# A change to a kernel

A Trainium2 kernel in raw Bass. Each change is traced through the code before it is run; then its result is given, and at the end why.

## The inputs

From the reference program:

~~~python
D_MODEL = 1024
BATCH = 1
SEQ = 256
DEPTH = 2
D_MIX = D_MODEL
HG_WIDTH = D_MIX // 2
HG_HEAD_DIM = 128
HG_HEADS = HG_WIDTH // HG_HEAD_DIM
HG_CHUNK = 64
NSA_WIDTH = D_MIX - HG_WIDTH
NSA_HEAD_DIM = 64
NSA_HEADS = NSA_WIDTH // NSA_HEAD_DIM
NSA_KV_GROUPS = 2
NSA_HPG = NSA_HEADS // NSA_KV_GROUPS
CMP_BLOCK = 32
CMP_STRIDE = 16
CMP_HIDDEN = 128
SLC_BLOCK = 64
SLC_TOPK = 16
SLC_LOCAL = 2
WINDOW = 512
Q_BLOCK = 64
N_BUCKETS = 32
MAX_DISTANCE = 128
D_FF = ((8 * D_MODEL // 3 + 255) // 256) * 256
ALPHA = (2.0 * DEPTH) ** 0.25
BETA = (8.0 * DEPTH) ** -0.25
KV_W = NSA_KV_GROUPS * NSA_HEAD_DIM
SPLIT_SIZES = (HG_WIDTH, HG_WIDTH, HG_WIDTH, HG_WIDTH, NSA_WIDTH, KV_W, KV_W, KV_W, KV_W, KV_W, KV_W, 3 * NSA_HEADS)
D_IN = sum(SPLIT_SIZES)
NEG = -1e30
BIG = 1e9
PLE_DIM = 256
Q_BLOCK_2 = 128
EPS = 1e-6
MLA_HEADS = 8
MLA_Q_RANK = 256
MLA_KV_RANK = 128
MLA_NOPE = 64
MLA_ROPE = 32
MLA_V = 64
ROPE_THETA = 10000.0
DIFF_HEADS = 4
DIFF_QK = 64
DIFF_V = 128
def setup_inputs(seed=0):
    out = dict(first_inputs(seed))
    for name, value in second_inputs(seed + 1).items():
        if name != "x":
            out[name + "_2"] = value
    return out
def setup_inputs(seed=0):
    import zlib
    import numpy as np
    out = dict(_drawn_inputs(seed))
    spreads = {}
    factors = {'hg_lb_param': 3.218,
     'hg_norm_w': 8.0,
     'cmp_pos_k': 8.0,
     'cmp_pos_v': 8.0,
     'rel_bias': 6.722,
     'g_q_lora_2': 8.0,
     'g_kv_lora_2': 7.511,
     'g_mla_q_2': 8.0,
     'g_mla_k_2': 8.0,
     'lam_q2_2': 6.424,
     'lam_k2_2': 3.379,
     'g_win_q_2': 7.715,
     'g_win_k_2': 8.0,
     'conv_b_2': 4.36,
     'g_ple_in_2': 5.563}
    for name, (base, spread) in spreads.items():
        noise = np.random.default_rng([zlib.crc32(name.encode()), seed]).standard_normal(out[name].shape)
        drawn = base * np.exp(spread * noise) if base else spread * noise
        out[name] = jnp.asarray(drawn.astype(out[name].dtype))
    for name, factor in factors.items():
        out[name] = (out[name] * factor).astype(out[name].dtype)
    return out
~~~

## The kernel

This version passes the check below. Parts that the changes do not touch are left out, as marked.

~~~python
from contextlib import ExitStack
import numpy as np
import concourse.bass as bass
from concourse import mybir
F32 = mybir.dt.float32
F32R = mybir.dt.float32r
ACT = mybir.ActivationFunctionType
ALU = mybir.AluOpType
AX = mybir.AxisListType
P = 128
S = 256
T = S // P
D = 1024
KT = D // P
FF = 2816
FT = FF // P
L = 2
HD = 4
NEG = -1e30
ALPHA = (2.0 * L) ** 0.25
# ... lines 21 to 41 left out
def ffn_order():
    order = []
    for i in range(FT):
# ... lines 45 to 47 left out
    return order + [f"down{FT - 1}"]
# ... lines 49 to 56 left out
def banks1():
# ... lines 58 to 81 left out
    work("lna0", "lna1", "lna2", "lna3", "yt0", "yt1", "yt2", "yt3", *[f"gu{i}" for i in range(FT)])
# ... lines 83 to 85 left out
def banks2():
# ... lines 87 to 116 left out
    work("yt0", "yt1", "yt2", "yt3", *[f"gu{i}" for i in range(FT)])
    out.extend([("down0", 0), ("down1", 2)])
    work("zt0", "zt1", "zt2", "zt3")
# ... lines 120 to 123 left out
class Layer:
    def __init__(self, block, reg):
        self.block, self.reg = block, reg
class Count:
    def __init__(self, sem, per_layer, before=0):
        self.sem, self.per, self.before = sem, per_layer, before
        self.seen = [0, 0]
    def __call__(self, at, n):
        base = self.before + (L * self.per[0] if at.block else 0)
        if self.per[at.block] == 0:
            return self.sem, base + n
        return self.sem, at.reg * self.per[at.block] + (base + n)
class Banks:
# ... lines 137 to 149 left out
    def bank(self, at, name):
        return self.use[at.block][name][0]
    def value(self, at, name, plus):
        bank, k = self.use[at.block][name]
        before = L * self.per[0][bank] if at.block else 0
        return at.reg * self.per[at.block][bank] + (before + k + plus)
# ... lines 156 to 159 left out
    def read(self, at, name):
        return self.free_sem[self.bank(at, name)], self.value(at, name, 2)
# ... lines 162 to 164 left out
        return self.free_sem[self.bank(at, name)], 1
PER_LAYER = dict(
    act_step=(10, 25), dve_step=(33, 86), pool_step=(0, 2),
    x_hi=(10, 20), x_ready=(4, 6), mean=(4, 0), rstd=(4, 0),
    blocks_ready=(1, 0), blocks_hi=(1, 0), blocks_lo=(1, 0), hid_bias=(1, 0), hid_ready=(1, 0),
    lb_diff=(1, 0), lb_exp=(1, 0), soft=(1, 0), sig_in=(3, 0), sig=(3, 0),
    decay_in=(9, 0), decay=(8, 0), q_decay=(8, 0), k_decay=(8, 0), pv_done=(9, 0),
    ho_squared=(1, 0), ho_rstd=(2, 0), ho_done=(1, 0), ho_hi=(1, 0), ho_lo=(1, 0),
# ... lines 173 to 179 stand in the diff
    mla_roped=(0, 1), od_squared=(0, 1), od_rstd=(0, 1), sink_in=(0, 1), sink_exp=(0, 1), o3_ready=(0, 1),
    gate_sig=(0, 8), merge_ready=(0, 8), merge_hi=(0, 8), merge_lo=(0, 8), conv_ready=(0, 22),
    ple_sig=(0, 4), ple_done=(0, 4),
)
LO = [("dve", 0, 5), ("dve", 1, 5), ("pool", 0, 2), ("dve", 2, 5), ("dve", 3, 5), ("pool", 1, 2), ("dve", 4, 5)]
CONSTS = dict(ident=(0, 128), level=(128, 448), valid=(576, 32), own_head=(608, 8), row=(616, 512))
N_CONST = 616 + 512
PARAM1 = dict(lbp=(0, 8), layer=(8, 1), gnorm=(9, 1), pos=(10, 32), w2k=(42, 64), w2v=(106, 64))
# ... lines 188 to 191 left out
N_PARAM2 = 578
def program(nc, stream, x_in, consts_in, onehot_in, rb_in, flip_in, param1_in, rows1_in,
            pos_in, freq_in, band_in, param2_in, rows2_in, pe_in, out):
    ctx = ExitStack()
    base_units = [0, L * N1]
    n_units = [N1, N2]
    total_units = L * (N1 + N2)
    with ctx:
        top = [nc.sbuf_base + (-nc.sbuf_base) % 32]
        def sb(name, shape, dtype=F32, at=None):
            size = 4 * int(np.prod(shape[1:]))
            if at is None:
                at = top[0]
                top[0] += size + (-size) % 32
            assert at + size <= nc.sbuf_usable_end, (name, at + size)
            return nc.alloc_sbuf_tensor_at(name, shape, dtype, offset=at)
        def sem(name):
            return ctx.enter_context(nc.semaphore(name))
# ... lines 210 to 217 left out
        ones = sb("ones", [P, P])
        mean_ones = sb("mean_ones", [P, P])
        eps5 = sb("eps5", [P, 1])
        eps6 = sb("eps6", [P, 1])
        stat = sb("stat", [P, 64])
        o_base = top[0]
        o_t_hi = sb("o_t_hi", [P, 12, S], F32R)
        o_t_lo = sb("o_t_lo", [P, 12, S], F32R)
# ... lines 226 to 231 stand in the diff
        bias = sb("bias", [P, NH, 384])
        bias_c = sb("bias_c", [P, T, NH, 16])
        one = 4 * D
        hgrn = top[0]
        hq = sb("hq", [P, HD, S])
        log_f = sb("log_f", [P, HD, S])
        hk = sb("hk", [P, HD, S])
        hv = sb("hv", [P, T, 512])
# ... lines 240 to 261 left out
        blocks_hi, blocks_lo = blocks_hl[:, :, :, 0, :], blocks_hl[:, :, :, 1, :]
        z = sb("z", [P, 4, 384], at=hgrn)
        p_t = sb("p_t", [P, 2, 384], at=hgrn + 2 * one)
        no = sb("no", [P, T, 512], at=hgrn + 5 * one)
        no2 = sb("no2", [P, 512], at=hgrn + 6 * one)
        junk = sb("junk", [P, D], at=hgrn + 4 * one)
        gs = sb("gs", [P, 2, S], at=hgrn + 3 * one)
        hs = sb("hs", [P, 2, S], at=hgrn + 3 * one + one // 2)
# ... lines 270 to 276 stand in the diff
        y = sb("y", [P, T, D])
        top[0] = y_at
        o3 = sb("o3", [P, T, 3 * 512])
        gl_at = top[0]
        gl = sb("gl", [P, 24, S])
        z_at = top[0]
        z2 = sb("z2", [P, 4, 512])
        sq2 = sb("sq2", [P, T, 512])
# ... lines 285 to 305 left out
        pe_t = sb("pe_t", [P, 2, S], at=dv_at)
        pe_hi = sb("pe_hi", [P, 2, S], F32R, at=dv_at + one // 2)
        pe_lo = sb("pe_lo", [P, 2, S], F32R, at=dv_at + one)
# ... lines 309 to 333 left out
        def par2(name):
            a, n = PARAM2[name]
            return param2[:, a:a + n]
        ident = const("ident")
        banks = Banks([sem(f"bank_full{b}") for b in range(8)], [sem(f"bank_free{b}") for b in range(8)],
                      [banks1(), banks2()])
# ... lines 340 to 342 left out
        before = dict(unit_begun=RING, x_ready=2, lo_dve=RING - 2, lo_pool=3)
        c = {}
        for name, per in PER_LAYER.items():
            c[name] = Count(sem(name), per, before.get(name, 0))
        unit_begun = Count(sem("unit_begun"), (N1, N2), RING)
        hi_done = Count(sem("hi_done"), (N1, N2))
        lo_dve = Count(sem("lo_dve"), (N1 // RING * 5, N2 // RING * 5), 5)
        lo_pool = Count(sem("lo_pool"), (N1 // RING * 2, N2 // RING * 2), 2)
        x_hi, x_ready = c["x_hi"], c["x_ready"]
        setup_pe, setup_dve, setup_pool = sem("setup_pe"), sem("setup_dve"), sem("setup_pool")
# ... lines 353 to 361 stand in the diff
                for g in range(2):
                    src = b[64 * g:64 * g + 64, two]
                    dst = blocks[64 * two:64 * two + 64, kv, :, 16 * g:16 * g + 15]
                    for half in range(2):
                        yield dst[:, 8 * half:8 * half + 8, :], src[:, :, half:half + 15]
        def read_p(eng, at, i):
            eng.wait_ge(*banks.full(at, f"p{i}"))
            if i >= 2:
# ... lines 370 to 377 left out
            else:
                ins = eng.activation(target, source, ACT.Copy)
# ... lines 380 to 386 left out
        def read_p2(eng, at, i):
# ... lines 388 to 393 left out
            else:
                ins = eng.activation(target, source, ACT.Copy)
            ins.then_inc(*banks.frees(at, f"p{i}"))
        def read_mt(eng, at, n):
# ... lines 398 to 402 left out
            else:
                ins = eng.activation(target, source, ACT.Copy)
# ... lines 405 to 412 left out
        class Step:
            def __init__(self, eng, count):
                self.eng, self.count, self.n = eng, count, 0
                self.block = 0
# ... lines 417 to 422 left out
            def end(self, name):
                want = PER_LAYER[name][self.at.block]
                if self.n != want:
                    print("STEPS", name, self.at.block, self.n, "table has", want)
        block = ctx.enter_context(nc.Block())
        @block.sync
        def _(sp):
            sp.dma_start(x[:], x_in.rearrange("(t p) d -> p t d", p=P)).then_inc(x_in_sem, 16)
            sp.dma_start(consts[:], consts_in).then_inc(consts_in_sem, 16)
# ... lines 432 to 437 stand in the diff
            with sp.Fori(0, (total_units + RING) // RING) as r:
                for i in range(RING):
                    engine, rank, per_round = LO[i]
                    sp.wait_ge((lo_pool if engine == "pool" else lo_dve).sem, r * per_round + (rank + 1))
                    sp.dma_start(raw[:, i, :], stream[bass.ds(r * RING + i, 1)].rearrange("a p n -> (a p) n")
                                 ).then_inc(raw_full[i], 16)
# ... lines 444 to 449 stand in the diff
            def start(self, at):
                self.at, self.next = at, RING - 1
            def prefetch(self, at):
                self.at, self.next = at, 0
                self.upto(RING - 1)
            def upto(self, end):
                for u in range(self.next, end):
                    i = u % RING
                    if self.part == "hi":
                        self.eng.wait_ge(*unit_landed(self.at, u))
                        self.eng.wait_ge(*unit_begun(self.at, u - RING + 2))
                        self.eng.activation(w_hi[:, i, :], raw[:, i, :], ACT.Copy).then_inc(hi_done.sem, 1)
                    elif LO[i][0] == self.part:
                        self.eng.wait_ge(*hi_done(self.at, u + 1))
                        self.eng.tensor_tensor(w_lo[:, i, :], raw[:, i, :], w_hi[:, i, :].bitcast(F32),
                                               ALU.subtract).then_inc(
# ... lines 466 to 469 left out
        def unit_landed(at, u):
            rounds = base_units[at.block] // RING + u // RING + 1
            return raw_full[u % RING], at.reg * (16 * (n_units[at.block] // RING)) + 16 * rounds
        @block.tensor
        def _(pe):
            def use_unit(at, u):
                pe.wait_ge(*lo_taken(at, u))
            def feature_major(at, u, target, hi, lo, kts, begin=True, w0=0, k0=0, arrive=None):
# ... lines 478 to 480 left out
                for kt in range(kts):
                    if arrive and kt % 2 == 0:
                        pe.wait_ge(*banks.read(at, f"{arrive}{kt // 2}"))
                    w = slice(w0 + kt * P, w0 + (kt + 1) * P)
# ... lines 485 to 520 left out
            def feed_forward(at, uid, hidden_hi, hidden_lo):
                for i in range(FT + 1):
                    if i < FT:
# ... lines 524 to 530 left out
                    if i >= 1:
# ... lines 532 to 536 left out
                        ends = token_major(at, uid[f"down{k}"], wide(0), hidden_hi, hidden_lo, k % 2, 1, D, k == 0, k == FT - 1)
                ends[0].then_inc(*banks.fills(at, "down0"))
                ends[1].then_inc(*banks.fills(at, "down1"))
            def first_block(at):
                uid = place(UNITS1)
                for j in range(4):
                    if j == 0:
                        pe.wait_ge(*x_ready(at, 0))
# ... lines 545 to 554 left out
                for kv in range(2):
                    for half in range(2):
                        u = uid[f"w1{'kv'[kv]}{half}"]
                        use_unit(at, u)
                        for j in range(8):
                            w = slice(j * P, (j + 1) * P)
# ... lines 561 to 680 left out
                def nsa_weigh(i):
# ... lines 682 to 689 left out
                    o = slice(h * 64, h * 64 + 64)
# ... lines 691 to 730 left out
                pe.wait_ge(*params(at))
                add_rows(at, ["lna0", "lna1", "lna2", "lna3"], 0)
                for j in range(4):
                    if j == 0:
                        pe.wait_ge(*x_ready(at, 2))
# ... lines 736 to 738 left out
            def second_block(at):
# ... lines 740 to 753 left out
                def heads_turned(name, n, slot, first, blocks_k):
                    pe.wait_ge(*banks.free(at, name))
                    pe.wait_ge(*c["head_ready"](at, n))
                    b = bank[banks.bank(at, name)]
                    for k in range(blocks_k):
                        for t in range(T):
                            mm = pe.transpose(b[:, k * S + t * P:k * S + (t + 1) * P],
                                              qn[:, slot, t, (first + k) * P:(first + k + 1) * P], ident)
# ... lines 762 to 768 stand in the diff
                    transposed(at, f"xt{j}", lambda k, t: y[:, t, (2 * j + k) * P:(2 * j + k + 1) * P])
                pe.wait_ge(*params(at))
                add_rows(at, ["gp0", "gp1"], 0, rows2)
                pe.wait_ge(*banks.free(at, "c"))
                feed([f"c{k}" for k in range(4)], x_t_hi, x_t_lo, pair_of(0, 416), 2, 416, ["c"],
                     arrive="xt")
                pe.wait_ge(*banks.free(at, "dq"))
                feed([f"dq{k}" for k in range(4)], x_t_hi, x_t_lo, pair_of(2, 512), 2, 512, ["dq"])
# ... lines 777 to 807 left out
                def scores2(i):
# ... lines 809 to 819 left out
                    if i < WIN:
                        rows_of = slice(64 * (i % 2), 64 * (i % 2) + 64)
                        q, k = dq_t[rows_of, i // 2, :], dk_t[rows_of, i // 2, :]
                    elif i < MLA:
                        rows_of = slice(64 * (h // 4), 64 * (h // 4) + 64)
# ... lines 825 to 838 left out
                def weigh2(i):
# ... lines 840 to 845 left out
                    for t in range(T):
                        for kk in range(T):
                            if i < WIN:
                                v, o = dv[:, kk, (i % 4) * P:(i % 4 + 1) * P], slice((i % 4) * P, (i % 4 + 1) * P)
                            elif i < MLA:
                                v, o = sv[:, kk, 64 * (h // 4):64 * (h // 4) + 64], slice(64 * h, 64 * h + 64)
                            else:
                                v, o = mv[:, kk, h, :], slice(64 * h, 64 * h + 64)
# ... lines 854 to 925 left out
            with pe.Fori(0, L) as l:
                first_block(Layer(0, l))
            with pe.Fori(0, L) as l:
                second_block(Layer(1, l))
        @block.scalar
        def _(act):
            step = Step(act, c["act_step"])
            split = Splitter(act, "hi")
            def load_params(at):
                act.wait_ge(*x_ready(at, 0))
                act.dma_start(param1[:], param1_in[bass.ds(at.reg, 1)].rearrange("a p n -> (a p) n")
                              ).then_inc(params_loaded.sem, 16)
                act.dma_start(rows1[:], rows1_in[bass.ds(at.reg, 1)].rearrange("a p n -> (a p) n")
                              ).then_inc(params_loaded.sem, 16)
            def round_bank(at, name, target, n):
                act.wait_ge(*banks.full(at, name))
                act.activation(target, bank[banks.bank(at, name)][:, 0:n], ACT.Copy).then_inc(x_hi.sem, 1)
            def read_bank(at, name, target, source, func=ACT.Copy):
# ... lines 944 to 954 left out
            def first_block(at):
# ... lines 956 to 961 left out
                act.wait_ge(*params(at))
                split.ahead(uid["kc"])
                act.wait_ge(*banks.full(at, "kc"))
                for n, (dst, src) in enumerate(block_copies("kc", 0)):
                    ins = act.activation(dst, src, ACT.Copy)
                ins.then_inc(*banks.frees(at, "kc"))
                split.ahead(uid["vc"])
                for h in range(4):
                    split.ahead(uid[f"hg{h}"])
                    read_bank(at, f"hg{h}", hg[:, h, :], lambda b: b[:, 0:S], ACT.Silu)
                    if h == 0:
# ... lines 973 to 975 left out
                        act.activation(blocks_hi, blocks[:], ACT.Copy).then_inc(c["blocks_hi"].sem, 1)
# ... lines 977 to 1036 left out
                for i in range(2 * NH + LAG1):
# ... lines 1038 to 1043 left out
                    if i == 2:
                        act.wait_ge(*c["ho_done"](at, 1))
                        act.activation(o_t_hi[:, 0:4, :], t1[:], ACT.Copy).then_inc(c["ho_hi"].sem, 1)
                    if i >= LAG1 and (i - LAG1) % 2 == 0:
                        read_p(act, at, i - LAG1)
                for j in range(2):
                    round_bank(at, f"nt{j}", o_t_hi[:, 4 + 2 * j:6 + 2 * j, :], 512)
                split.ahead(uid["wo7"])
# ... lines 1052 to 1058 stand in the diff
                                   ).then_inc(c["gate_silu"].sem, 1)
                    act.wait_ge(*banks.read(at, f"gu{i}"))
                    if i >= 2:
                        act.wait_ge(*unit_begun(at, uid[f"down{i - 2}"] + 2))
                    act.activation(hs_hi[:, i % 2, :], hs[:, i % 2, :], ACT.Copy).then_inc(c["h_hi"].sem, 1)
                split.ahead(N1 - 1)
# ... lines 1065 to 1078 stand in the diff
                    step(act.activation(sq2[:].rearrange("p t n -> p (t n)"), x[:, t, :], ACT.Square,
                                        accum_out=stat[:, 4 + t:5 + t]))
                    step(act.activation(stat[:, 6 + t:7 + t], stat[:, 4 + t:5 + t], ACT.Ln, bias=eps6[:],
                                        scale=1.0 / D))
                    act.activation(stat[:, 8 + t:9 + t], stat[:, 6 + t:7 + t], ACT.Exp, scale=-0.5
                                   ).then_inc(c["x_rstd"].sem, 1)
            def round_gained(at, name, target, gain, kts=2):
                act.wait_ge(*banks.full(at, name))
                for k in range(kts):
                    ins = act.activation(target[:, k, :], bank[banks.bank(at, name)][:, k * S:(k + 1) * S], ACT.Copy,
# ... lines 1089 to 1101 left out
                step(act.activation(v, v, ACT.Ln, bias=eps6[:], scale=scale))
                act.activation(v, v, ACT.Exp, scale=-0.5).then_inc(c["head_rstd"].sem, 1)
            def read_heads(at, name, target, gain):
                act.wait_ge(*banks.full(at, name))
                n = target.shape[1] * S if len(target.shape) == 3 else S
                act.activation(target, bank[banks.bank(at, name)][:, 0:n], ACT.Copy, scale=gain
                               ).then_inc(*banks.frees(at, name))
            def second_block(at):
# ... lines 1110 to 1120 stand in the diff
                for t in range(T):
                    act.wait_ge(*banks.full(at, f"pp{t}"))
                    for h in range(2):
                        ins = act.activation(e[:, t, h * 512:h * 512 + 512], bank[2 * t + h][:], ACT.Copy)
                    ins.then_inc(*banks.frees(at, f"pp{t}"))
                for j in range(4):
                    round_gained(at, f"xt{j}", x_t_hi[:, 2 * j:2 * j + 2, :],
                                 lambda k: par2("g_mix")[:, 2 * j + k:2 * j + k + 1])
# ... lines 1129 to 1133 left out
                act.activation(stat[:, 18:20], stat[:, 16:18], ACT.Exp, scale=-0.5).then_inc(c["ple_rstd"].sem, 2)
                split.ahead(uid["c3"])
                act.wait_ge(*banks.full(at, "c"))
                for t in range(T):
# ... lines 1138 to 1140 left out
                    step(act.activation(kr[:, t, :], bank[t][:, 384:416], ACT.Copy))
# ... lines 1142 to 1152 left out
                act.wait_ge(*c["gains_ready"](at, 1))
# ... lines 1154 to 1156 left out
                for t in range(T):
                    ins = act.activation(dv[:, t, :], bank[2 + t][:], ACT.Copy)
# ... lines 1159 to 1165 left out
                for t in range(T):
                    act.activation(sv[:, t, :], bank[2 + t][:, P:2 * P], ACT.Copy)
# ... lines 1168 to 1172 left out
                for h in range(2):
                    ins = act.activation(qk[:, 0, 4 * h:4 * h + 4, :].rearrange("p n d -> p (n d)"),
                                         bank[h][:, 0:384], ACT.Copy)
# ... lines 1176 to 1179 left out
                for h in range(2):
                    b = bank[h][:].rearrange("p (n two d) -> p n two d", two=2, d=64)
                    act.activation(qk[:, 0, 8 + 4 * h:12 + 4 * h, 0:64], b[:, :, 0, :], ACT.Copy)
                    ins = act.activation(mv[:, 0, 4 * h:4 * h + 4, :], b[:, :, 1, :], ACT.Copy)
                ins.then_inc(*banks.frees(at, "ukv0"))
                act.activation(qk[:, 0, 8:16, 64:96], kr[:, 0, :].unsqueeze(1).broadcast_to([P, 8, 32]), ACT.Copy
# ... lines 1186 to 1228 left out
                for m in range(8):
                    if m >= 2:
                        act.activation(gl[:, 3 * m:3 * m + 3, :], gl[:, 3 * m:3 * m + 3, :], ACT.Sigmoid
                                       ).then_inc(c["gate_sig"].sem, 1)
                    split.ahead(uid[f"br{(3 * m + 2) // 2}"])
                    act.wait_ge(*c["merge_ready"](at, m + 1))
                    act.activation(x_t_hi[:, m, :], merged[:, m % 2, :], ACT.Copy).then_inc(c["merge_hi"].sem, 1)
                split.ahead(uid["wo7"])
                act.preload_act_table_set("natural_log_exp_and_others")
                rms_stats(at, 1)
# ... lines 1239 to 1245 stand in the diff
                    act.wait_ge(*banks.read(at, f"gu{i}"))
                    if i >= 2:
                        act.wait_ge(*unit_begun(at, uid[f"down{i - 2}"] + 2))
                    act.activation(hs2_hi[:, i % 2, :], hs2[:, i % 2, :], ACT.Copy).then_inc(c["h_hi"].sem, 1)
                split.ahead(uid[f"down{FT - 1}"])
                act.preload_act_table_set("natural_log_exp_and_others")
                rms_stats(at, 2)
# ... lines 1253 to 1258 stand in the diff
                        act.wait_ge(*banks.full(at, f"pg{n // 2}"))
                    if n >= 2:
                        act.wait_ge(*c["ple_done"](at, n - 1))
                    act.activation(ple[:, n % 2, :], bank[n][:], ACT.Sigmoid).then_inc(c["ple_sig"].sem, 1)
                step.end("act_step")
            act.wait_ge(table_dve, 1)
            for t in range(T):
                ins = act.activation(dist[:, t, :], pos_f[:, 0:S], ACT.Abs, scale=-1.0, bias=pos_f[:, S + t:S + t + 1])
# ... lines 1267 to 1272 left out
            for (c0, n, first) in ((0, P, P), (P, S, 0)):
                act.dma_start(bias_r[:, :, c0:c0 + n],
                              bass.AP(rev_dram.tensor, first, [[1, P], [384, NH], [1, n]])).then_inc(bias_loaded, 16)
            act.wait_ge(setup_pool, POOL_SETUP)
            split.prefetch(Layer(0, 0))
            with act.Fori(0, L) as l:
                first_block(Layer(0, l))
            with act.Fori(0, L) as l:
                second_block(Layer(1, l))
        @block.vector
        def _(dve):
            step = Step(dve, c["dve_step"])
            split = Splitter(dve, "dve")
            def rest_of_bank(at, name, hi_count, hi, target):
                dve.wait_ge(*x_hi(at, hi_count))
                dve.tensor_tensor(target, bank[banks.bank(at, name)][:].rearrange("p (k s) -> p k s", s=S),
                                  hi.bitcast(F32), ALU.subtract).then_inc(*banks.frees(at, name))
            def layer_norm(at, which, sums, rows):
# ... lines 1291 to 1303 left out
                for t in range(T):
# ... lines 1305 to 1317 left out
                    for h in range(2):
# ... lines 1319 to 1324 left out
                        elif h == 1:
                            ins.then_inc(x_ready.sem, 1)
                dve.wait_ge(*x_ready(at, which * T + T))
                dve.nop().then_inc(*banks.frees(at, f"{rows}3"))
            def first_block(at):
# ... lines 1330 to 1334 left out
                dve.wait_ge(*params(at))
# ... lines 1336 to 1339 left out
                dve.tensor_tensor(lbc[:, 20:24], a0, m, ALU.subtract)
                dve.tensor_tensor(lbc[:, 24:28], a1, m, ALU.subtract).then_inc(c["lb_diff"].sem, 1)
# ... lines 1342 to 1350 left out
                dve.tensor_tensor(blocks_lo, blocks[:], blocks_hi.bitcast(F32), ALU.subtract
# ... lines 1352 to 1367 left out
                step(dve.tensor_tensor(lb, lb, lbc[:, 20:24], ALU.subtract))
                step(dve.tensor_scalar(lb, lb, par1("layer"), None, ALU.mult))
# ... lines 1370 to 1383 left out
                dve.scalar_tensor_tensor(log_f[:], log_f[:], 0.0, t1[:], ALU.min, ALU.subtract
# ... lines 1385 to 1419 left out
                def decays(n):
# ... lines 1421 to 1423 left out
                    if n == 0:
                        v = e.rearrange("p (h t s) -> p h t s", h=HD, t=T)
                        b = log_f[:].rearrange("p h (t s) -> p h t s", t=T)
                        dve.tensor_tensor(v[:, :, 0, :], b[:, :, 0, P - 1:P].broadcast_to([P, HD, P]), b[:, :, 0, :],
                                          ALU.subtract)
                        dve.tensor_copy(v[:, :, 1, :], b[:, :, 1, :]).then_inc(c["decay_in"].sem, 1)
                    else:
# ... lines 1431 to 1434 left out
                        dve.tensor_tensor(v[:, :, 0, :], ref, b[:, :, 0, :], ALU.subtract)
                        dve.tensor_tensor(v[:, :, 1, :], b[:, :, 1, :], ref, ALU.subtract
# ... lines 1437 to 1491 left out
                dve.tensor_tensor(zc3, zc3, mc.unsqueeze(2).broadcast_to([P, 16, 16]), ALU.subtract
# ... lines 1493 to 1509 left out
                for i in range(2 * NH + LAG1):
# ... lines 1511 to 1530 left out
                    if i == 3:
                        dve.wait_ge(*c["ho_hi"](at, 1))
                        dve.tensor_tensor(o_t_lo[:, 0:4, :], t1[:], o_t_hi[:, 0:4, :].bitcast(F32), ALU.subtract
# ... lines 1534 to 1565 left out
                    if t == 0:
                        step(ins)
                ins.then_inc(c["no_ready"].sem, 1)
                dve.nop().then_inc(*banks.frees(at, "ow"))
                for j in range(2):
                    rest_of_bank(at, f"nt{j}", 5 + j, o_t_hi[:, 4 + 2 * j:6 + 2 * j, :], o_t_lo[:, 4 + 2 * j:6 + 2 * j, :])
                split.ahead(uid["wo7"])
                layer_norm(at, 0, "mix", "lna")
# ... lines 1574 to 1579 stand in the diff
                        dve.wait_ge(*c["h_hi"](at, i - 1))
                    dve.tensor_tensor(hs[:, i % 2, :], gs[:, i % 2, :], bank[banks.bank(at, f"gu{i}")][:, S:2 * S], ALU.mult
                                      ).then_inc(*banks.frees(at, f"gu{i}"))
                    dve.wait_ge(*c["h_hi"](at, i + 1))
                    dve.tensor_tensor(hs_lo[:, i % 2, :], hs[:, i % 2, :], hs_hi[:, i % 2, :].bitcast(F32), ALU.subtract
                                      ).then_inc(c["h_lo"].sem, 1)
                split.ahead(N1 - 1)
                layer_norm(at, 1, "down", "lnb")
                step.end("dve_step")
            def rms_apply(at, which):
                for t in range(T):
                    dve.wait_ge(*c["x_rstd"](at, 2 * which + t + 1))
                    dve.tensor_scalar(y[:, t, :], x[:, t, :], stat[:, 8 + t:9 + t], None, ALU.mult
                                      ).then_inc(c["y_ready"].sem, 1)
            def rest_gained(at, name, hi_count, hi, target, gain, kts=2):
                dve.wait_ge(*x_hi(at, hi_count))
                for k in range(kts):
# ... lines 1597 to 1602 stand in the diff
                                  sq2[:, :, 0:64 * heads].rearrange("p t (h d) -> p t h d", d=64), AX.X, ALU.add
                                  ).then_inc(c["head_ms"].sem, 1)
            def head_scale(at, name, n, heads, b0, slot):
                dve.wait_ge(*c["head_rstd"](at, n))
                r = head_ms[:, 0:T * heads].rearrange("p (t h) -> p t h", t=T)
                for t in range(T):
                    ins = dve.tensor_tensor(qn[:, slot, t, 0:64 * heads].rearrange("p (h d) -> p h d", d=64),
                                            bank[b0 + t][:, 0:64 * heads].rearrange("p (h d) -> p h d", d=64),
# ... lines 1611 to 1618 left out
            def weighted(target, b0, r, heads):
                for t in range(T):
                    ins = dve.tensor_tensor(target(t).rearrange("p (h d) -> p h d", h=heads),
                                            bank[b0 + t][:].rearrange("p (h d) -> p h d", h=heads),
                                            r[:, :, t].unsqueeze(2).broadcast_to([P, heads, 512 // heads]), ALU.mult)
                return ins
            def second_block(at):
                uid = place(UNITS2)
# ... lines 1627 to 1635 stand in the diff
                                  ).then_inc(c["lam_sums"].sem, 1)
                dve.tensor_scalar(par2("g_dq"), par2("g_dq"), 0.125, None, ALU.mult)
                dve.tensor_scalar(par2("g_sq"), par2("g_sq"), 0.125, None, ALU.mult)
                dve.tensor_scalar(par2("g_do"), par2("g_do"), par2("lam_init")[:, 1:2], None, ALU.mult
                                  ).then_inc(c["gains_ready"].sem, 1)
                dve.wait_ge(*c["lam_exp"](at, 1))
                step(dve.tensor_tensor(lam[:, 2:3], lam[:, 1:2], lam[:, 0:1], ALU.subtract))
                step(dve.tensor_tensor(lam[:, 2:3], lam[:, 2:3], par2("lam_init")[:, 0:1], ALU.subtract))
# ... lines 1644 to 1647 left out
                dve.wait_ge(*c["ple_rstd"](at, 2))
# ... lines 1649 to 1671 left out
                dve.wait_ge(*c["gains_ready"](at, 1))
# ... lines 1673 to 1697 left out
                for i in range(ITEMS + 2):
# ... lines 1699 to 1726 left out
                    if i == 7:
# ... lines 1728 to 1736 left out
                        dve.tensor_tensor(x1, x1, a2, ALU.subtract)
# ... lines 1738 to 1793 left out
                for m in range(8):
# ... lines 1795 to 1810 left out
                    dve.tensor_tensor(x_t_lo[:, m, :], v, x_t_hi[:, m, :].bitcast(F32), ALU.subtract
                                      ).then_inc(c["merge_lo"].sem, 1)
                split.ahead(uid["wo7"])
                def add_to_x(name, which):
                    for t in range(T):
                        dve.wait_ge(*banks.full(at, f"{name}{t}"))
                        for h in range(2):
                            v = x[:, t, h * 512:h * 512 + 512]
                            ins = dve.tensor_tensor(v, v, bank[2 * t + h][:], ALU.add)
                        ins.then_inc(x_ready.sem, 1)
                        dve.wait_ge(*x_ready(at, 2 * which + t + 1))
                        dve.nop().then_inc(*banks.frees(at, f"{name}{t}"))
                add_to_x("wo", 0)
                rms_apply(at, 1)
                for j in range(4):
# ... lines 1826 to 1831 stand in the diff
                        dve.wait_ge(*c["gate_silu"](at, i - 1))
                    g, v, w = bank[banks.bank(at, f"gu{i}")][:, 0:S], cv[:, i % 2, :], par2("conv")[:, 3 * i:3 * i + 3]
                    step(dve.tensor_scalar(v, g, w[:, 1:2], par2("conv_b")[:, i:i + 1], ALU.mult, ALU.add))
                    step(dve.scalar_tensor_tensor(v[:, 1:S], g[:, 0:S - 1], w[:, 0:1], v[:, 1:S], ALU.mult, ALU.add))
                    dve.scalar_tensor_tensor(v[:, 0:S - 1], g[:, 1:S], w[:, 2:3], v[:, 0:S - 1], ALU.mult, ALU.add
                                             ).then_inc(c["conv_ready"].sem, 1)
                    dve.wait_ge(*c["gate_silu"](at, i + 1))
                    if i >= 2:
# ... lines 1840 to 1843 left out
                    dve.tensor_tensor(hs2_lo[:, i % 2, :], hs2[:, i % 2, :], hs2_hi[:, i % 2, :].bitcast(F32), ALU.subtract
                                      ).then_inc(c["h_lo"].sem, 1)
                split.ahead(uid[f"down{FT - 1}"])
# ... lines 1847 to 1852 left out
                for n in range(4):
# ... lines 1854 to 1860 left out
                    if h:
                        dve.wait_ge(*c["ple_done"](at, n + 1))
                        dve.nop().then_inc(x_ready.sem, 1)
# ... lines 1864 to 1900 left out
            with dve.Fori(0, L) as l:
                first_block(Layer(0, l))
            with dve.Fori(0, L) as l:
                second_block(Layer(1, l))
        @block.gpsimd
        def _(pool):
# ... lines 1907 to 1964 left out
            pool.nop().then_inc(x_ready.sem, 2)
            split.prefetch(Layer(0, 0))
            with pool.Fori(0, L) as l:
                first_block(Layer(0, l))
            with pool.Fori(0, L) as l:
                second_block(Layer(1, l))
def columns(w):
    k, n = w.shape
    return w.reshape(k // P, P, n // P, P).transpose(2, 1, 0, 3).reshape(n // P, P, k)
def rows(w, kts):
    k, n = w.shape
    tiles = w.reshape(k // P, P, n)
    out = []
    for i in range(0, k // P, kts):
        part = tiles[i:i + kts]
        part = part.transpose(1, 0, 2).reshape(P, -1)
        out.append(np.concatenate([part, np.zeros((P, UNIT - part.shape[1]), np.float32)], axis=1))
    return np.stack(out)
def ffn_units(gate, up, down):
    g, u, d = columns(gate), columns(up), rows(down, 1)
    parts = []
    for i in range(FT):
# ... lines 1987 to 1989 left out
    return np.stack(parts + [d[FT - 1]])
def stream_first(a, l):
# ... lines 1992 to 1995 left out
    parts = [columns(kc), columns(vc), columns(g),
             a["cmp_w1_k"][l].reshape(2, 8, P, P).transpose(0, 2, 1, 3).reshape(2, P, UNIT),
             a["cmp_w1_v"][l].reshape(2, 8, P, P).transpose(0, 2, 1, 3).reshape(2, P, UNIT),
             columns(f), columns(q), rows(v, 2), columns(nq[:, pair]), columns(ks), columns(kw), rows(np.concatenate([vs, vw, gt], axis=1), 3),
             rows(a["w_out"][l], 1), ffn_units(a["w_ffn_gate"][l], a["w_ffn_up"][l], a["w_ffn_down"][l])]
    out = np.concatenate(parts)
    assert out.shape[0] == N1, out.shape
    return out
def stream_second(a, l):
# ... lines 2005 to 2007 left out
    by_tile = columns(gl).reshape(3, 8, P, UNIT).transpose(1, 0, 2, 3).reshape(24, P, UNIT)
    branch = np.stack([columns(a["w_branch_2"][l, b]) for b in range(3)], axis=1)
    branch = branch.reshape(12, 2, P, 512).transpose(0, 2, 1, 3).reshape(12, P, UNIT)
# ... lines 2011 to 2013 left out
    out = np.concatenate(parts)
    assert out.shape[0] == N2, out.shape
    return out
def params_second(a):
    def tiles(name, n):
        return a[name].reshape(L, n, P).transpose(0, 2, 1)
    def twice(name):
        return np.concatenate([a[name]] * 2, axis=1)[:, :, None]
    def everywhere(v):
        return np.broadcast_to(v[:, None, :], (L, P, v.shape[1]))
    conv = a["conv_w_2"].reshape(L, 3, FT, P).transpose(0, 3, 2, 1).reshape(L, P, 3 * FT)
    lam_init = np.array([0.8 - 0.6 * np.exp(-0.3 * l) for l in range(L)])
    parts = [tiles("g_mix_2", 8), tiles("g_ffn_2", 8), tiles("g_ple_in_2", 8), tiles("g_q_lora_2", 2),
             tiles("g_kv_lora_2", 1), twice("g_diff_q_2"), twice("g_diff_k_2"), twice("g_win_q_2"), twice("g_win_k_2"),
             a["g_diff_out_2"][:, :, None], conv, tiles("conv_b_2", FT), everywhere(a["g_mla_q_2"]),
             everywhere(a["g_mla_k_2"]), everywhere(a["win_sink_2"]), everywhere(a["lam_q1_2"]), everywhere(a["lam_q2_2"]),
             everywhere(a["lam_k1_2"]), everywhere(a["lam_k2_2"]),
# ... lines 2031 to 2037 stand in the diff
    return np.where(dist < 16, dist, np.minimum(large, 31))
def shape_constants():
    c = np.zeros((P, N_CONST), np.float32)
    p = np.arange(P)
    c[:, 0:P] = np.eye(P)
    for n, s in enumerate(LEVELS):
        t = p[(p // s) % 2 == 1]
        c[:, 128 + 64 * n:192 + 64 * n] = ((p[:, None] // (2 * s) == t[None, :] // (2 * s))
                                           & ((p[:, None] // s) % 2 == 0))
# ... lines 2047 to 2052 left out
    onehot = np.zeros((33, 384), np.float32)
# ... lines 2054 to 2057 left out
def kernel(**inputs):
# ... lines 2059 to 2062 left out
    stream = np.concatenate([stream_first(a, l) for l in range(L)] + [stream_second(a, l) for l in range(L)]
                            + [np.zeros((RING, P, UNIT), np.float32)])
    lbp = a["hg_lb_param"].reshape(L, HD, P).transpose(2, 0, 1).reshape(P, L * HD)
    cmp_pos = np.concatenate([a[f"cmp_pos_{kv}"].reshape(L, 16, P).transpose(0, 2, 1) for kv in "kv"], axis=2)
    param1 = np.concatenate([np.stack([lbp] * L), np.stack([np.full((P, 1), float(l), np.float32) for l in range(L)]),
                             a["hg_norm_w"].reshape(L, P, 1), cmp_pos, a["cmp_w2_k"], a["cmp_w2_v"]], axis=2)
    rows1 = np.stack([a["ln1_g"], a["ln1_b"], a["ln2_g"], a["ln2_b"]], axis=1)
    rb = np.concatenate([a["rel_bias"], np.full((1, 8), NEG, np.float32)])
    positions = a["positions_2"].reshape(S)
    pos = np.concatenate([np.broadcast_to(positions, (P, S)), positions.reshape(T, P).T], axis=1)
# ... lines 2073 to 2083 stand in the diff
        arrays[name] = np.ascontiguousarray(arrays[name])
        args.append(nc.dram_tensor(f"{name}", arrays[name].shape,
                                   mybir.dt.int32 if name == "positions" else F32, kind="ExternalInput").ap())
    args.append(nc.dram_tensor("y_out", (S, D), F32, kind="ExternalOutput").ap())
    program(nc, *args)
    r = run_bass_kernel_spmd(nc, [arrays], core_ids=[0])
    return r.results[0]["y_out"].reshape(1, S, D)
~~~

## The check

Each version is built for the chip and then run in the instruction-level simulator with its race detector on. The run must end, and the outputs must be finite and agree with the reference within bounds. A version can fail by a data race, a semaphore race, a deadlock, NaN or inf, wrong values, a read of memory that it has not written, or a refusal by the build. The simulator fills memory that was never written with NaN and refuses most reads of bytes that still belong to an earlier tile. The race detector takes semaphore waits and drains, with what follows from them, as order. Queue order serves between TensorE's matmuls and transposes, except in the row-tile case below; on another engine it does not order a compute instruction's write after an earlier compute instruction's read, whatever the distance. It also counts as data races, when nothing orders them, two engines on one PSUM bank and 32-partition quadrant, reads included; two matmuls from different row tiles of one tiling mode into one bank and quadrant; and two Pool instructions in which different Q7 cores both read or both write the same 16 partitions, the cores being counted from each operand's start partition. A wait on an engine's compute instruction covers its earlier compute instructions. Most reads of SBUF or PSUM bytes last written under another tensor's name are refused, padding included.

## Change 1, to the kernel above

~~~diff
--- before.py
+++ after.py
@@ -173,7 +173,7 @@
     gate_exp=(1, 0), zc_ready=(1, 0), pc_exp=(1, 0), pc_ready=(1, 0),
     z_ready=(16, 24), p_ready=(16, 24), p_used=(14, 20), no_ready=(1, 0),
     gate_silu=(22, 22), h_hi=(22, 22), h_lo=(22, 22),
-    pe_rounded=(0, 1), pe_split=(0, 1), ple_rstd=(0, 2), gains_ready=(0, 1), lam_sums=(0, 1), lam_exp=(0, 1),
+    pe_rounded=(1, 1), pe_split=(1, 1), ple_rstd=(0, 2), gains_ready=(0, 1), lam_sums=(0, 1), lam_exp=(0, 1),
     x_rstd=(0, 6), y_ready=(0, 6), c_rstd=(0, 1), cn_ready=(0, 1),
     head_sq=(0, 4), head_ms=(0, 4), head_rstd=(0, 4), head_ready=(0, 4),
     qk_act=(0, 1), qk_dve=(0, 1), mla_squared=(0, 2), mla_ms=(0, 2), mla_rstd=(0, 2), mla_scaled=(0, 2),
@@ -226,6 +226,7 @@
         dist = sb("dist", [P, T, S])
         dist_w = sb("dist_w", [P, T, S])
         rope_cs = sb("rope_cs", [P, T, 2, ROPE])
+        param2 = sb("param2", [P, N_PARAM2])
         arena = top[0]
         param1 = sb("param1", [P, N_PARAM1])
         rows1 = sb("rows1", [4, D])
@@ -270,7 +271,6 @@
         hs_hi = sb("hs_hi", [P, 2, S], F32R, at=hgrn + 7 * one)
         hs_lo = sb("hs_lo", [P, 2, S], F32R, at=hgrn + 7 * one + one // 2)
         top[0] = arena
-        param2 = sb("param2", [P, N_PARAM2])
         rows2 = sb("rows2", [4, D])
         e = sb("e", [P, T, D])
         y_at = top[0]
@@ -353,9 +353,11 @@
         pos_loaded, table_dve, table_act = sem("positions_loaded"), sem("table_dve"), sem("table_act")
         POOL_SETUP = 6
         LAST_X = 2 + L * 4 + L * 6
-        params_loaded = Count(sem("params_loaded"), (32, 48))
+        params_loaded = Count(sem("params_loaded"), (32, 16))
+        params2_loaded = Count(sem("params2_loaded"), (0, 16), 16)
+        embedding_loaded = Count(sem("embedding_loaded"), (16, 16))
         def params(at):
-            return params_loaded(at, (32, 48)[at.block])
+            return params_loaded(at, (32, 16)[at.block])
         def block_copies(name, kv):
             b = bank[dict(banks1())[name]][:, 0:S].rearrange("p (n j two) -> p two j n", two=2, j=8)
             for two in range(2):
@@ -432,6 +434,7 @@
             sp.dma_start(onehot[:], onehot_in).then_inc(small_in, 16)
             sp.dma_start(rb[:], rb_in).then_inc(small_in, 16)
             sp.dma_start(flip[:], flip_in).then_inc(small_in, 16)
+            sp.dma_start(param2[:], param2_in[0]).then_inc(params2_loaded.sem, 16)
             sp.dma_start(pos_i[:], pos_in).then_inc(pos_loaded, 16)
             sp.dma_start(freq[:], freq_in).then_inc(pos_loaded, 16)
             sp.dma_start(dist_w[:], band_in).then_inc(pos_loaded, 16)
@@ -444,6 +447,7 @@
             sp.wait_ge(x_ready.sem, LAST_X)
             sp.dma_start(out.rearrange("(t p) d -> p t d", p=P), x[:]).then_inc(stored, 16)
             sp.wait_ge(stored, 16)
+            sp.wait_ge(params2_loaded.sem, 16 + 16 * L)
         class Splitter:
             def __init__(self, eng, part):
                 self.eng, self.part = eng, part
@@ -762,7 +766,7 @@
                     mm.then_inc(*banks.fills(at, name))
                 pe.wait_ge(*banks.free(at, "pp0"))
                 pe.wait_ge(*banks.free(at, "pp1"))
-                pe.wait_ge(*c["pe_split"](at, 1))
+                pe.wait_ge(*c["pe_split"](at, 0))
                 feed(["pp0", "pp1"], pe_hi, pe_lo, wide(0), 1, D, ["pp0", "pp1"])
                 pe.wait_ge(*c["y_ready"](at, 2))
                 for j in range(4):
@@ -1052,7 +1056,10 @@
                 norm_stats(at, 0)
                 for j in range(4):
                     round_bank(at, f"yt{j}", x_t_hi[:, 2 * j:2 * j + 2, :], 512)
+                load_embedding(at, slice(0, 1))
                 for i in range(FT):
+                    if i == FT // 2:
+                        round_embedding(at)
                     split.ahead(uid[f"up{i}"])
                     act.wait_ge(*banks.full(at, f"gu{i}"))
                     act.activation(gs[:, i % 2, :], bank[banks.bank(at, f"gu{i}")][:, 0:S], ACT.Silu
@@ -1065,14 +1072,13 @@
                 act.preload_act_table_set("natural_log_exp_and_others")
                 norm_stats(at, 1)
                 step.end("act_step")
-            def load_params2(at):
-                act.wait_ge(*x_ready(at, 0))
-                act.dma_start(pe_t[:], pe_in[bass.ds(at.reg, 1)].rearrange("a p k s -> (a p) k s")
-                              ).then_inc(params_loaded.sem, 16)
-                act.dma_start(param2[:], param2_in[bass.ds(at.reg, 1)].rearrange("a p n -> (a p) n")
-                              ).then_inc(params_loaded.sem, 16)
-                act.dma_start(rows2[:], rows2_in[bass.ds(at.reg, 1)].rearrange("a p n -> (a p) n")
-                              ).then_inc(params_loaded.sem, 16)
+            def load_embedding(at, layer):
+                act.wait_ge(*x_ready(at, 2))
+                act.dma_start(pe_t[:], pe_in[layer].rearrange("a p k s -> (a p) k s")
+                              ).then_inc(embedding_loaded.sem, 16)
+            def round_embedding(at):
+                act.wait_ge(*embedding_loaded(at, 1))
+                act.activation(pe_hi[:], pe_t[:], ACT.Copy).then_inc(c["pe_rounded"].sem, 1)
             def rms_stats(at, which):
                 for t in range(T):
                     act.wait_ge(*x_ready(at, 2 * which - 1 + t))
@@ -1110,11 +1116,12 @@
                 uid = place(UNITS2)
                 split.start(at)
                 step.start(at)
-                load_params2(at)
+                act.wait_ge(*x_ready(at, 0))
+                act.dma_start(rows2[:], rows2_in[bass.ds(at.reg, 1)].rearrange("a p n -> (a p) n")
+                              ).then_inc(params_loaded.sem, 16)
                 act.preload_act_table_set("natural_log_exp_and_others")
                 rms_stats(at, 0)
-                act.wait_ge(*params(at))
-                act.activation(pe_hi[:], pe_t[:], ACT.Copy).then_inc(c["pe_rounded"].sem, 1)
+                act.wait_ge(*params2_loaded(at, 0))
                 act.wait_ge(*c["lam_sums"](at, 1))
                 act.activation(lam[:, 0:2], lam[:, 0:2], ACT.Exp).then_inc(c["lam_exp"].sem, 1)
                 split.ahead(uid["pp1"])
@@ -1239,7 +1246,10 @@
                 for j in range(4):
                     round_gained(at, f"yt{j}", x_t_hi[:, 2 * j:2 * j + 2, :],
                                  lambda k: par2("g_ffn")[:, 2 * j + k:2 * j + k + 1])
+                load_embedding(at, bass.ds(at.reg + 1, 1))
                 for i in range(FT):
+                    if i == FT // 2:
+                        round_embedding(at)
                     split.ahead(uid[f"up{i}"])
                     act.wait_ge(*c["conv_ready"](at, i + 1))
                     act.activation(gs2[:, i % 2, :], cv[:, i % 2, :], ACT.Gelu_apprx_tanh).then_inc(c["gate_silu"].sem, 1)
@@ -1253,6 +1263,9 @@
                 for j in range(4):
                     round_gained(at, f"zt{j}", x_t_hi[:, 2 * j:2 * j + 2, :],
                                  lambda k: par2("g_ple_in")[:, 2 * j + k:2 * j + k + 1])
+                act.wait_ge(*banks.read(at, "zt3"))
+                act.dma_start(param2[:], param2_in[bass.ds(at.reg + 1, 1)].rearrange("a p n -> (a p) n")
+                              ).then_inc(params2_loaded.sem, 16)
                 split.ahead(N2 - 1)
                 for n in range(4):
                     if n % 2 == 0:
@@ -1574,6 +1587,8 @@
                 for j in range(4):
                     rest_of_bank(at, f"yt{j}", 7 + j, x_t_hi[:, 2 * j:2 * j + 2, :], x_t_lo[:, 2 * j:2 * j + 2, :])
                 for i in range(FT):
+                    if i == FT // 2:
+                        rest_of_embedding(at)
                     split.ahead(uid[f"up{i}"])
                     dve.wait_ge(*c["gate_silu"](at, i + 1))
                     if i >= 2:
@@ -1597,6 +1612,9 @@
                     ins = dve.scalar_tensor_tensor(target[:, k, :], bank[banks.bank(at, name)][:, k * S:(k + 1) * S],
                                                    gain(k), hi[:, k, :].bitcast(F32), ALU.mult, ALU.subtract)
                 ins.then_inc(*banks.frees(at, name))
+            def rest_of_embedding(at):
+                dve.wait_ge(*c["pe_rounded"](at, 1))
+                dve.tensor_tensor(pe_lo[:], pe_t[:], pe_hi[:].bitcast(F32), ALU.subtract).then_inc(c["pe_split"].sem, 1)
             def head_means(at, n, heads):
                 dve.wait_ge(*c["head_sq"](at, n))
                 dve.tensor_reduce(head_ms[:, 0:T * heads].rearrange("p (t h) -> p t h", t=T),
@@ -1627,9 +1645,7 @@
                 split.start(at)
                 step.start(at)
                 rms_apply(at, 0)
-                dve.wait_ge(*params(at))
-                dve.wait_ge(*c["pe_rounded"](at, 1))
-                dve.tensor_tensor(pe_lo[:], pe_t[:], pe_hi[:].bitcast(F32), ALU.subtract).then_inc(c["pe_split"].sem, 1)
+                dve.wait_ge(*params2_loaded(at, 0))
                 products = rot[:, 0, 0:128]
                 step(dve.tensor_tensor(products, par2("lam_q"), par2("lam_k"), ALU.mult))
                 dve.tensor_reduce(lam[:, 0:2], products.rearrange("p (a d) -> p a d", a=2), AX.X, ALU.add
@@ -1826,6 +1842,8 @@
                     rest_gained(at, f"yt{j}", 13 + j, x_t_hi[:, 2 * j:2 * j + 2, :], x_t_lo[:, 2 * j:2 * j + 2, :],
                                 lambda k: par2("g_ffn")[:, 2 * j + k:2 * j + k + 1])
                 for i in range(FT):
+                    if i == FT // 2:
+                        rest_of_embedding(at)
                     split.ahead(uid[f"up{i}"])
                     dve.wait_ge(*banks.full(at, f"gu{i}"))
                     if i >= 2:
@@ -2031,7 +2049,7 @@
              everywhere(np.stack([lam_init, 1 - lam_init], axis=1).astype(np.float32))]
     out = np.concatenate(parts, axis=2)
     assert out.shape[2] == N_PARAM2, out.shape
-    return out
+    return np.concatenate([out, np.zeros((1, P, N_PARAM2), np.float32)])
 def bucket_of(dist):
     n = np.maximum(dist, 1).astype(np.float32)
     large = 16 + (np.log(n / 16) / np.log(np.float32(8.0)) * 16).astype(np.int32)
@@ -2073,11 +2091,12 @@
     theta = np.float32(10000.0) ** (-np.arange(ROPE, dtype=np.float32) / np.float32(ROPE))
     token, key = np.arange(S).reshape(T, P).T[:, :, None], np.arange(S)
     band = np.where(np.abs(key - token) <= 128, 0.0, 1e30).astype(np.float32)
+    pe = a["p_2"][:, 0].transpose(0, 2, 1).reshape(L, 2, P, S).transpose(0, 2, 1, 3)
     rows2 = np.concatenate([a["g_ple_2"][:, None], np.zeros((L, 3, D), np.float32)], axis=1)
     arrays = dict(stream=stream, x_in=a["x"][0], consts=consts, onehot=onehot, rb=rb,
                   flip=np.eye(P, dtype=np.float32)[::-1], param1=param1, rows1=rows1, positions=pos,
                   freq=np.broadcast_to(theta, (P, ROPE)), band=band, param2=params_second(a), rows2=rows2,
-                  pe=a["p_2"][:, 0].transpose(0, 2, 1).reshape(L, 2, P, S).transpose(0, 2, 1, 3))
+                  pe=np.concatenate([pe, np.zeros((1, P, 2, S), np.float32)]))
     nc = bacc.Bacc("TRN2", target_bir_lowering=False, num_devices=1, dynamic_dma_scratch_size=1024)
     args = []
     for name in arrays:
~~~

### Trace

1. The diff, in order.
 - `PER_LAYER`: `pe_rounded` and `pe_split` go from (0, 1) to (1, 1).
 - `param2` moves below `arena`, out of the part both blocks reuse.
 - `params_loaded` becomes (32, 16); new `params2_loaded` (0, 16) with 16 before; new `embedding_loaded` (16, 16).
 - SP: loads `param2_in[0]` at setup; at the end waits for `16 + 16 * L`.
 - PE: waits `pe_split(at, 0)` before `pp0`/`pp1`.
 - ACT first block: `load_embedding` before the feed-forward, `round_embedding` at i = 11.
 - ACT second block: only `rows2` is loaded at the start; the next layer's embedding loads before the feed-forward, and the next `param2` after `zt3`.
 - DVE: `rest_of_embedding` at i = 11 in both blocks; waits on `params2_loaded`.
 - Host: `param2` and `pe` gain a third, zero layer.

2. Host shapes. `param2_in` has L + 1 = 3 layers; `bass.ds(at.reg + 1, 1)` reads 1 and then 2, in bounds. `pe` also has 3; `slice(0, 1)` reads 0, then the second block reads 1 and 2. The added zeros are float32 of the matching trailing shape. `at.reg + 1` is the same kind of expression as `r * RING + i`.

3. `params2_loaded`. In block 1 the value is reg * 16 + 16 + 0: 16 for layer 0 and 32 for layer 1. The increments are SP's 16, then 16 after each layer's `zt3`, 48 in all, which is SP's last wait. ACT passes its wait for 16 before it issues the load reaching 32, so two of these loads are never in flight together. Each wait is for the full total of its load.

4. Is `param2` overwritten while still read? The last readers are `round_gained` and `rest_gained` on zt3 with `g_ple_in`. ACT waits `banks.read(at, "zt3")`, the free value k + 2, which DVE's `rest_gained` raises through `banks.frees`. DVE first waited on `x_hi`, so ACT's read is covered as well. The in-place `g_dq` scaling by 0.125 lands on a fresh copy each layer, because the whole tile is reloaded. Any Pool reader stands in lines 1907 to 1964, which are left out.

5. `params_loaded`. Block 0 gives 32 per layer from `param1` and `rows1`. Block 1 starts from 2 * 32 = 64 and needs 80, then 96; `rows2` supplies 16 per layer. PE still waits `params(at)` before `add_rows` of `gp0`. ACT and DVE, which read `param2`, wait on the other semaphore. The counts agree.

6. `pe_split` and `pe_rounded`. First blocks raise each to 1 and 2. In block 1 layer 0, `pe_split(at, 0)` is 2 * 1 + 0 = 2, already supplied; in layer 1 it is 3, supplied by layer 0's feed-forward. `pe_rounded(at, 1)` asks 1, 2, 3, 4. Neither count is short, and layer 1's first block reloads layer 0's embedding after any reuse of those bytes.

7. Can the loops deadlock at i = 11? ACT runs `round_embedding` at the top of the trip and needs only the DMA. DVE at i = 11 waits on that rounding, having finished trip 10, which is what ACT needs for `banks.read(gu10)`. In the second block ACT rounds before it waits for `conv_ready(at, 12)`, and DVE handles the embedding before trip 11's convolution. No cycle.

8. When may the DMA write `pe_t`? `x_ready(at, 2)` in block 0 is 2 + 4 * reg + 2, after the first layer norm of both halves; in block 1 it is 10 + 6 * reg + 2, after both additions of `wo`. Attention is consumed by then. The bytes of `pe_t`, `pe_hi` and `pe_lo` begin at `dv_at`, whose definition is left out, as are the addresses of `cv`, `gs2`, `hs2` and `ple`. Whether those overlap the now longer lifetime cannot be settled here.
 The printed part of the layout is as follows. Relative to `arena`, `rows2` and `e` take 12288 bytes, `o3` 12288, `gl` 24576, `z2` 8192, `sq2` 4096, ending at 61440. The first block's `hgrn` is at 704 + 4096 + 12288 + 1024 = 18112, and `hs_lo` ends at 18112 + 32768 = 50880. A `dv_at` at or past 61440 would miss the feed-forward buffers of block 0; nothing printed places it there or elsewhere.

9. Space. The first block's layout grows by 2336 bytes (578 * 4 rounded up to 32) and the second's total is unchanged. The total cannot be formed.

10. The wait for the embedding itself. Load: `act.dma_start(pe_t[:], ...).then_inc(embedding_loaded.sem, 16)`. Wait: `act.wait_ge(*embedding_loaded(at, 1))`. What value is that? `Count.__call__` returns `at.reg * self.per[at.block] + (base + n)`, with n added unscaled.
 - Block 0, layer 0: 0 + 0 + 1 = 1, while the load ends at 16.
 - Block 0, layer 1: 16 + 1 = 17, while the load ends at 32.
 - Block 1, layer 0: base 2 * 16 = 32, so 33 against 48.
 - Block 1, layer 1: 49 against 64.
 
 Every wait is 15 short. The neighbouring `params` passes 32 or 16, in units of semaphore counts, so n is not a number of loads.

11. Does a wait for 1 cover the load? The Trainium skill's DMA page states that the semaphore counts up to 16 engines finishing independently and that only the full 16 means all data landed. This load is issued from ACT, on HWDGE. Its partition dimension is 128 on both sides, so k = 16, each engine posts one +1, and the page measured 25 to 44 % still stale after `sem >= 1`. So `act.activation(pe_hi[:], pe_t[:], ACT.Copy)` may read partitions whose write is not ordered before it.

12. Does another wait close that gap? Between issue and use ACT runs eleven feed-forward trips, with waits on `gu`, `unit_begun` and the splitter's units. Those concern other DMAs and other engines; none follows from completion of this load. Issue on the same queue gives no completion order either, by the same page. DVE's read of `pe_t` in `rest_of_embedding` is ordered only behind `pe_rounded`, so it inherits the same gap. The elapsed time is not order.

13. Weighing. The counts, bounds and prefetch of `param2` close. The short wait is present in all four layer passes, first met in block 0, layer 0, i = 11: a DMA write of `pe_t` against an ACT read with only a partial count between. It would escape only if the detector treats the 16 increments as one event. The unseen overlap at `dv_at` ranks below it. The forecast is a data race on `pe_t`.

Verdict before the run: it fails with a data race (chance of passing: 24 in 100).

### Result

The version failed with a semaphore race.

~~~text
SemaphoreRace: Activation (I-8535) waits for semaphore $212 embedding_loaded >= 1, which can be met part-way through Activation (I-8303) (incremented it to 16): on hardware the wait may pass before all of it has landed.
~~~

## Trying a fix

Step 10 found this fault: the message's `embedding_loaded >= 1` is its block 0, layer 0 value, and the load raises the semaphore to 16. The repair must count all 16 increments, at the one wait that all four layer passes share. The `params` and `params2_loaded` waits already ask full totals.

~~~diff
--- before.py
+++ after.py
@@ -1078,5 +1078,5 @@
                               ).then_inc(embedding_loaded.sem, 16)
             def round_embedding(at):
-                act.wait_ge(*embedding_loaded(at, 1))
+                act.wait_ge(*embedding_loaded(at, 16))
                 act.activation(pe_hi[:], pe_t[:], ACT.Copy).then_inc(c["pe_rounded"].sem, 1)
             def rms_stats(at, which):
~~~

The waits become 16, 32, 48 and 64, each the full total of its load, and each is passed before the next load is issued, so no two embedding loads are in flight together. DVE inherits the order through `pe_rounded`. No count is out of reach, and space is unchanged. The risk left is a hidden second fault: an overlap at `dv_at`, or a left-out reader of `param2` that still waits on `params_loaded`. Chance of passing: 80 in 100.

The patched version passed the check.

The pass confirms that the full-total waits 16, 32, 48 and 64 can be met, and that neither the layout at `dv_at` nor a left-out reader of `param2` fails the check; the patched version was not run on a chip. This cures the fault: the rounding now follows the whole load in all four layer passes. It gives up no part of the change, and the early loads still stand before the feed-forward trips. No other printed wait needs mending.

## Why change 1 failed

The deciding rule is in the Trainium skill's DMA page: the semaphore counts SDMA engines that finish independently, and only the full 16 means that all data landed. The checker reports the partial wait itself.

Before the change `pe_t` was one of three loads on `params_loaded`, and `params(at)` asked for all 48 of a layer before the rounding.

A chip is exposed too. A wait for 1 can pass with much of `pe_t` not landed. Eleven feed-forward trips stand between load and wait, so stale values on a given run are not certain (not run).

The trace in hindsight. Steps 10 and 11 reached the cause, the right waits and the right skill rule; only the class was wrong. Step 13 turned it into "a data race on `pe_t`" without checking the two classes against each other. The check lists a data race and a semaphore race as separate failures, and step 11 had just shown `embedding_loaded(at, 1)` being met by any one of 16 engine increments. That is the fault at the wait itself, before any access to `pe_t` is judged.

Step 13 also took treating the 16 as one event for the only other outcome. The checker does split them, and names the wait.

The other recounts hold: `params2_loaded` at 16, 32 and 48, `pe_split` at 2 and 3, and `params_loaded` at 80 and 96. The patched version passes with all of them unchanged.

To carry over. When a change adds a DMA semaphore wait through a counting helper that adds its argument unscaled, check that the argument is in increments (16 per DMA) and not in loads; a wait whose value falls part-way through the 16 increments of a DMA not yet known complete, as 1 or 17 does here, can pass before all of its data has landed, and the check reports it as a semaphore race.
